# A change to a kernel

A Trainium2 kernel in raw Bass for eight cores. Each change is traced through the code before it is run; then its result is given, and at the end why.

## The inputs

From the reference program:

~~~python
D_MODEL = 1024
BATCH = 8
SEQ = 4096
DEPTH = 1
GLA_HEADS = 4
GLA_DK = 128
GLA_DV = 256
GLA_QK_W = GLA_HEADS * GLA_DK
GLA_V_W = GLA_HEADS * GLA_DV
GATE_RANK = 16
GATE_NORM = 16.0
CHUNK = 64
CONV_W = 1024
CONV_WIDTH = 3
MIX_W = GLA_V_W + CONV_W
SPLITS = [GLA_QK_W, GLA_QK_W, GLA_V_W, GLA_V_W, GATE_RANK, GATE_RANK,
          CONV_W, CONV_W, CONV_W, CONV_W]
IN_W = sum(SPLITS)
EPS = 1e-6
def setup_inputs(seed: int = 0) -> dict:
    key = jax.random.key(seed)
    ks = jax.random.split(key, 14)
    nrm = lambda k_, shp, sc: jax.random.normal(k_, shp, jnp.float32) * sc
    return {
        "x": nrm(ks[0], (BATCH, SEQ, D_MODEL), 1.0),
        "norm_g": 1.0 + nrm(ks[1], (DEPTH, D_MODEL), 0.02),
        "w_in": nrm(ks[2], (DEPTH, D_MODEL, IN_W), D_MODEL ** -0.5),
        "w_gk_f": nrm(ks[3], (DEPTH, GATE_RANK, GLA_QK_W), GATE_RANK ** -0.5),
        "b_gk_f": nrm(ks[4], (DEPTH, GLA_QK_W), 0.1),
        "w_gk_b": nrm(ks[5], (DEPTH, GATE_RANK, GLA_QK_W), GATE_RANK ** -0.5),
        "b_gk_b": nrm(ks[6], (DEPTH, GLA_QK_W), 0.1),
        "gla_norm_g": 1.0 + nrm(ks[7], (DEPTH, GLA_DV), 0.02),
        "conv_w": nrm(ks[8], (DEPTH, CONV_WIDTH, CONV_W), CONV_WIDTH ** -0.5),
        "conv_b": nrm(ks[9], (DEPTH, CONV_W), 0.02),
        "w_out": nrm(ks[10], (DEPTH, MIX_W, D_MODEL), MIX_W ** -0.5),
        "final_g": 1.0 + nrm(ks[11], (D_MODEL,), 0.02),
    }
~~~

## The kernel

This version passes the check below. Parts that the changes do not touch are left out, as marked.

~~~python
import numpy as np
from contextlib import ExitStack
import concourse.bass as bass
import concourse.mybir as mybir
from concourse.bass_utils import run_bass_kernel_spmd
F32 = mybir.dt.float32
BF16 = mybir.dt.bfloat16
I16 = mybir.dt.int16
AF = mybir.ActivationFunctionType
ALU = mybir.AluOpType
D = 1024
KC = 8
NH = 4
IN_W = 7200
EPS = 1e-6
OQ, OK_, OV, OZA, OLR, OB, OC, OH, OZC = 0, 512, 1024, 2048, 3072, 3104, 4128, 5152, 6176
QSCALE = 128.0 ** -0.5
CONV_OFF = (OH, OC, OZC, OB)
CONV_BANK = (2, 3, 0, 1)
def build(S=4096):
    NT = S // 128
    NG = S // 512
    UNITS = KC * NG
    U_END = (NG, 3 * NG, 5 * NG, 8 * NG)
    nc = bass.Bass("TRN2", target_bir_lowering=False, dynamic_dma_scratch_size=8192)
    x_d = nc.dram_tensor("x", [S, D], F32, kind="ExternalInput").ap()
    norm_g_d = nc.dram_tensor("norm_g", [D], F32, kind="ExternalInput").ap()
    w_in_d = nc.dram_tensor("w_in", [D, IN_W], F32, kind="ExternalInput").ap()
    w_gk_f_d = nc.dram_tensor("w_gk_f", [16, 512], F32, kind="ExternalInput").ap()
    b_gk_f_d = nc.dram_tensor("b_gk_f", [512], F32, kind="ExternalInput").ap()
    w_gk_b_d = nc.dram_tensor("w_gk_b", [16, 512], F32, kind="ExternalInput").ap()
    b_gk_b_d = nc.dram_tensor("b_gk_b", [512], F32, kind="ExternalInput").ap()
    gng_d = nc.dram_tensor("gla_norm_g", [256], F32, kind="ExternalInput").ap()
    conv_w_d = nc.dram_tensor("conv_w", [3, D], F32, kind="ExternalInput").ap()
    conv_b_d = nc.dram_tensor("conv_b", [D], F32, kind="ExternalInput").ap()
    w_out_d = nc.dram_tensor("w_out", [2048, D], F32, kind="ExternalInput").ap()
    final_g_d = nc.dram_tensor("final_g", [D], F32, kind="ExternalInput").ap()
    out_d = nc.dram_tensor("out", [S, D], F32, kind="ExternalOutput").ap()
    yT_d = nc.dram_tensor("yT_scratch", [16, 128, S], BF16, kind="Internal").ap()
    t2_d = nc.dram_tensor("t2_scratch", [NH, NG, 128, 1024], F32, kind="Internal").ap()
# ... lines 41 to 44 left out
    fills = [0] * 8
    def number(bank, key):
        fills[bank] += 1
        fill_no[key] = (bank, fills[bank])
    def first_part(h, n):
        lo, hi = 4 * U_END[h], 4 * U_END[h + 1]
        if n < 0:
            return lo
        return min(hi, lo + 2 + n * (hi - lo - 2) // (NT - 1))
    for t in range(NT):
        number(4 + t % 2, ("x", t))
    for g in range(NG):
        number(6, ("lr", g))
        for part in range(4):
            number(CONV_BANK[part], ("conv", 4 * g + part))
    for h in range(NH):
        for j in range(NG + 1):
            if j == 0 and h:
                number(6, ("Y", h * 16 - 1))
            if j < NG:
                r = h * NG + j
                number(0, ("gkf", r))
                number(1, ("gkb", r))
                number(2, ("q", r))
                number(3, ("k", r))
                number(4, ("vz_hi", r))
                number(6, ("vz_lo", r))
            if j:
                r = h * NG + j - 1
                number(0, ("T", r))
                number(1, ("A0", r))
                if j == NG and h < NH - 1:
                    for p in range(first_part(h, -1), first_part(h, 0)):
                        number(CONV_BANK[p % 4], ("conv", p))
                number(0, ("S_hi", r))
                number(1, ("A1", r))
                number(0, ("S_lo", r))
        for n in range(NT):
            if n < NT - 1:
                number(7, ("S", h * NT + n))
            if h < NH - 1:
                for p in range(first_part(h, n), first_part(h, n + 1)):
                    number(CONV_BANK[p % 4], ("conv", p))
            number(4 + n % 2, ("O", h * NT + n))
            if n % 2 and n >= 3:
                number(6, ("Y", h * 16 + (n - 3) // 2))
    number(6, ("Y", NH * 16 - 1))
    for t in range(NT):
        for half in range(2):
            number(2 * (t % 2) + half, ("out", 2 * t + half))
    with ExitStack() as st:
        def sb(name, shape, dt, stack=st, side=None):
            return stack.enter_context(nc.sbuf_tensor(name, shape, dt, side=side))
        def sem(name):
            return st.enter_context(nc.semaphore(name))
        ps = st.enter_context(nc.psum_tensor("ps", [128, 8, 512], F32))
        psh = ps.bitcast(BF16)
        ident = sb("ident", [128, 128], BF16, side="right")
        pmask = sb("pmask", [128, 2, 128], BF16, side="right")
        rm = sb("rm", [128, 512], F32, side="right")
        gcol = sb("gcol", [128, KC], F32, side="right")
        gngc = sb("gngc", [128, 2], F32, side="right")
# ... lines 107 to 114 left out
        Dall = sb("Dall", [128, 2, NT], F32, side="right")
        junk_o = sb("junk_o", [128, 256], BF16, side="right")
        T = [sb("T%d" % i, [128, 256], F32, side="right") for i in range(2)]
        with ExitStack() as p1:
            gexp = sb("gexp", [128, KC, 128], F32, p1, "right")
            junk_x = sb("junk_x", [128, D], BF16, p1, "right")
            xt = [sb("xt%d" % i, [128, D], F32, p1, "right") for i in range(6)]
            xn = [sb("xn%d" % i, [128, D], BF16, p1, "right") for i in range(4)]
        v = sb("v", [128, NT, 256], BF16, side="right")
        sbs = sb("sbs", [128, NT, 256], BF16, side="right")
        qf = sb("qf", [128, S], BF16, side="right")
        qb = sb("qb", [128, S], BF16, side="right")
        ktokf = sb("ktokf", [128, NT, 128], BF16, side="right")
        attm = sb("attm", [128, NT, 128], BF16, side="right")
        with ExitStack() as p4:
            yt = [None, None]
            yt[1] = sb("yt1", [128, 16, 512], BF16, p4)
            yt[0] = sb("yt0", [128, 16, 512], BF16, p4)
            wo = sb("wo", [128, 16, D], BF16, p4)
            r4 = [sb("r4_%d" % i, [128, D], F32, p4) for i in range(3)]
            fg = sb("fg", [128, D], F32, p4)
            x4 = [sb("x4_%d" % i, [128, D], F32, p4) for i in range(3)]
        hT = sb("hT", [128, NG, KC, 512], BF16)
        wc = [sb("wc%d" % i, [128, KC, 4, 128], BF16) for i in range(2)]
        wq = sb("wq", [128, KC, 128], BF16)
        wk = sb("wk", [128, KC, 128], BF16)
        wvz = sb("wvz", [128, KC, 512], BF16)
        with ExitStack() as p5:
            junk_r = sb("junk_r", [128, D], BF16, p5)
        u = [sb("u%d" % i, [128, 514], F32) for i in range(3)]
        ystg = [sb("ystg%d" % i, [128, 2, 512], BF16) for i in range(2)]
        t2r = [sb("t2r%d" % i, [128, 4, 256], F32) for i in range(2)]
        kf = sb("kf", [128, 512], BF16)
        kb = sb("kb", [128, 512], BF16)
        ktokb = sb("ktokb", [128, 4, 128], BF16)
        with ExitStack() as pr:
            sp = sb("sp", [128, 2, 512], F32, pr)
            cum = sb("cum", [128, 2, 512], F32, pr)
            E = sb("E", [128, 2, 512], F32, pr)
            Ei = sb("Ei", [128, 2, 512], F32, pr)
            sg = [sb("sg%d" % i, [128, 2, 256], F32, pr) for i in range(2)]
        with ExitStack() as pf:
            hcs = [sb("hcs%d" % i, [128, 512], F32, pf) for i in range(2)]
            sgz = [sb("sgz%d" % i, [128, 512], F32, pf) for i in range(3)]
            t1 = [sb("t1_%d" % i, [128, 512], F32, pf) for i in range(2)]
            yc = [sb("yc%d" % i, [128, 512], BF16, pf) for i in range(2)]
            sf = [sb("sf%d" % i, [128, 256], BF16, pf) for i in range(4)]
            ytok = [sb("ytok%d" % i, [128, 256], BF16, pf) for i in range(4)]
        with ExitStack() as py:
            y3 = sb("y3", [128, 2, S], BF16, py)
        wst = [r4[0], r4[1], r4[2], fg]
        def wo_at(c):
            return (4, 0, 12, 8)[c // 4] + c % 4
        full_s = [sem("bank%d_filled" % b) for b in range(8)]
        free_s = [sem("bank%d_evacuated" % b) for b in range(8)]
        s_cst, s_ld, s_wg, s_wlr = sem("const_set"), sem("const_loaded"), sem("wg_loaded"), sem("wlr_loaded")
        s_nb, s_gexp = sem("nbias_done"), sem("gexp_done")
        s_x = [sem("x_loaded%d" % i) for i in range(6)]
        s_ss, s_ln, s_rstd, s_xn = sem("sumsq_done"), sem("ln_done"), sem("rstd_done"), sem("xn_done")
        s_wc = [[sem("wc%d_%d_loaded" % (i, j)) for j in range(4)] for i in range(2)]
        s_wq, s_wk, s_wvz = sem("wq_loaded"), sem("wk_loaded"), sem("wvz_loaded")
        s_sgz, s_halo = sem("sgz_steps"), sem("halo_done")
        s_ta, s_tb, s_tc, s_yc = sem("tap1_done"), sem("tap0_done"), sem("tap2_done"), sem("yc_done")
        s_ycst = [sem("yc_stored%d" % i) for i in range(2)]
        s_sp, s_cum, s_E, s_Ei, s_D = sem("sp_done"), sem("cum_done"), sem("E_done"), sem("Ei_done"), sem("Dall_done")
        s_v, s_sg, s_att = sem("v_done"), sem("sg_steps"), sem("att_f_copied")
        s_To, s_sbs, s_sf = sem("odd_bwd_state_done"), sem("sbs_done"), sem("sf_done")
# ... lines 182 to 191 left out
        def full(key):
            bank, no = fill_no[key]
            return full_s[bank], no
        def free(key):
            bank, no = fill_no[key]
            return free_s[bank], no
        def halos_of(i):
            c, g = divmod(i, NG)
            return 16 * c + (2 * g + 3 if g < NG - 1 else 16)
        def stat_cols(i):
            o = 4 * (i % 16)
            return stat[:, o:o + 1], stat[:, o + 1:o + 2], stat[:, o + 2:o + 3]
        def tile_cols(t):
            o = 4 * (t % 4)
            return stat_t[:, o:o + 1], stat_t[:, o + 1:o + 2], stat_t[:, o + 2:o + 3]
        def odd_states(h, n):
            return h * (NT // 2 - 1) + (NT - 1 - n) // 2 + 1
        def group_of(r):
            return NG - 1 - r % NG
        with nc.Block() as block:
            @block.tensor
            def _(e):
                def before(key):
                    bank, no = fill_no[key]
                    if no > 1:
                        e.wait_ge(free_s[bank], no - 1)
                    return bank
                def conv_part(p):
                    i, part = divmod(p, 4)
                    c, g = divmod(i, NG)
                    b = before(("conv", p))
                    if g == 0:
                        e.wait_ge(s_wc[c % 2][part], 16 * (c // 2 + 1))
                    if c == 0 and part == 0:
                        e.wait_ge(*free(("x", 4 * g + 2)))
                        e.wait_ge(*free(("x", 4 * g + 3)))
                    for k in range(KC):
                        ins = e.matmul(ps[:, b, :], lhsT=wc[c % 2][:, k, part, :], rhs=hT[:, g, k, :],
                                       start=(k == 0), stop=(k == KC - 1))
                    ins.then_inc(full_s[b], 1)
# ... lines 232 to 241 left out
                for t in range(NT):
# ... lines 243 to 247 left out
                    if t >= 4:
                        if t % 4 == 0:
                            lowrank(t // 4 - 1)
                        conv_part(t - 4)
                lowrank(NG - 1)
                for p in range(4 * NG - 4, 4 * NG):
                    conv_part(p)
                for h in range(NH):
                    hc = slice(h * 128, (h + 1) * 128)
                    def gates(r):
                        tok = slice(group_of(r) * 512, (group_of(r) + 1) * 512)
                        if r == 0:
                            e.wait_ge(s_wg, 32)
                            e.wait_ge(*free(("lr", NG - 1)))
                        b = before(("gkf", r))
                        e.matmul(ps[:, b, :], lhsT=wg[:, 0, hc], rhs=lrT[:, tok], start=True, stop=True).then_inc(full_s[b], 1)
                        b = before(("gkb", r))
                        e.matmul(ps[:, b, :], lhsT=wg[:, 1, hc], rhs=lrT[:, tok], start=True, stop=True).then_inc(full_s[b], 1)
                    def q_proj(r):
                        b = before(("q", r))
                        if r % NG == 0:
                            e.wait_ge(s_wq, 16 * (h + 1))
                        for k in range(KC):
                            ins = e.matmul(ps[:, b, :], lhsT=wq[:, k, :], rhs=hT[:, group_of(r), k, :], start=(k == 0), stop=(k == KC - 1))
                        ins.then_inc(full_s[b], 1)
                    def k_proj(r):
                        b = before(("k", r))
                        if r % NG == 0:
                            e.wait_ge(s_wk, 16 * (h + 1))
                        for k in range(KC):
                            ins = e.matmul(ps[:, b, :], lhsT=wk[:, k, :], rhs=hT[:, group_of(r), k, :], start=(k == 0), stop=(k == KC - 1))
                        ins.then_inc(full_s[b], 1)
# ... lines 280 to 312 left out
                    def bwd_products(which, r):
                        b = before((which, r))
                        n0 = 4 * group_of(r) + (3 if which == "S_hi" else 1)
                        e.wait_ge(*free(("T", r)))
                        e.wait_ge(s_v, 2 * r + (1 if which == "S_hi" else 2))
                        for j in range(2):
                            n = n0 - j
                            if n:
                                ins = e.matmul(ps[:, b, j * 256:(j + 1) * 256], lhsT=ktokb[:, n % 4, :], rhs=v[:, n, :],
                                               start=True, stop=True)
                        ins.then_inc(full_s[b], 1)
                    def y_transposes(m):
                        b = before(("Y", m))
                        for j2 in range(2):
                            e.wait_ge(*free(("O", 2 * m + j2)))
                        for j2 in range(2):
                            for j in range(2):
                                ins = e.transpose(psh[:, b, j * 256 + j2 * 128:j * 256 + (j2 + 1) * 128],
                                                  ytok[(2 * m + j2) % 4][:, j * 128:(j + 1) * 128], ident[:])
                        ins.then_inc(full_s[b], 1)
                    r0 = h * NG
                    gates(r0)
                    q_proj(r0)
                    k_proj(r0)
                    if h:
                        y_transposes(16 * h - 1)
                    vz_proj("vz_hi", r0)
                    vz_proj("vz_lo", r0)
                    for r in range(r0 + 1, r0 + NG):
                        gates(r)
                        vz_proj("vz_hi", r)
                        key_transposes(r - 1)
                        scores("A0", r - 1)
                        q_proj(r)
                        bwd_products("S_hi", r - 1)
                        scores("A1", r - 1)
                        k_proj(r)
                        bwd_products("S_lo", r - 1)
                        vz_proj("vz_lo", r)
                    r = r0 + NG - 1
                    key_transposes(r)
                    scores("A0", r)
                    if h < NH - 1:
                        conv_part(4 * U_END[h])
                    bwd_products("S_hi", r)
                    scores("A1", r)
                    if h < NH - 1:
                        conv_part(4 * U_END[h] + 1)
                    bwd_products("S_lo", r)
                    def fwd_product(n):
# ... lines 363 to 366 left out
                    def chunk_out(n):
                        i = h * NT + n
                        ch = slice(n * 128, (n + 1) * 128)
                        b = before(("O", i))
                        if n == 0:
                            e.wait_ge(*free(("vz_hi", h * NG + NG - 1)))
                            e.wait_ge(*free(("A1", h * NG + NG - 1)))
                            e.wait_ge(s_sbs, (NT - 1) * (h + 1))
                        e.matmul(ps[:, b, 0:256], lhsT=attm[:, n, :], rhs=v[:, n, :], start=True, stop=False)
                        if n:
                            if n < NT - 1:
                                e.matmul(ps[:, b, 0:256], lhsT=qb[:, ch], rhs=sbs[:, n, :], start=False, stop=False)
                            e.wait_ge(s_sf, h * (NT - 1) + n)
                            e.matmul(ps[:, b, 0:256], lhsT=qf[:, ch], rhs=sf[n % 4][:], start=False, stop=True).then_inc(full_s[b], 1)
                        else:
                            e.matmul(ps[:, b, 0:256], lhsT=qb[:, ch], rhs=sbs[:, n, :], start=False, stop=True).then_inc(full_s[b], 1)
                    def slot(n):
                        if n < NT - 1:
                            fwd_product(n)
                        if h < NH - 1:
                            for p in range(first_part(h, n), first_part(h, n + 1)):
                                conv_part(p)
                        chunk_out(n)
                        if n % 2 and n >= 3:
                            y_transposes(16 * h + (n - 3) // 2)
                    if h < NH - 1:
                        for n in range(NT):
                            slot(n)
                def out_mm(t, half, cs):
                    g, tt = t // 4, t % 4
                    key = ("out", 2 * t + half)
                    if cs[0] == 8:
                        before(key)
                    if cs[0] == 8 and tt == 0 and half == 0:
                        e.wait_ge(s_yt[g % 2], 64 * (g // 2 + 1))
                    b = fill_no[key][0]
                    for c in cs:
                        if t == 0 and half == 0 and c in (8, 12):
                            e.wait_ge(s_wol[(c - 8) // 4], 16)
                        if t == 0 and half == 0 and c == 0:
                            e.wait_ge(s_wos, 8)
                        if c in (6, 7):
# ... lines 409 to 415 left out
                EARLY = list(range(8, 16)) + list(range(6))
                LATE = [6, 7]
                def out_late(t, half):
                    e.wait_ge(*free(("Y", 16 * (NH - 1) + t // 2)))
                    out_mm(t, half, LATE)
# ... lines 421 to 431 left out
                for t in range(2, NT):
                    for half in range(2):
# ... lines 434 to 437 left out
                        elif n == NT:
                            y_transposes(16 * NH - 1)
                        n += 1
            @block.scalar
            def _(e):
                def rms_rstd(i, src, n_elems, junk_ap):
# ... lines 444 to 448 left out
                    e.activation(out=rstd, in_=lnv, func=AF.Exp, scale=-0.5).then_inc(s_rstd, 1)
                def conv_part(p):
                    i, part = divmod(p, 4)
                    if part == 0:
                        e.wait_ge(*full(("conv", p)))
                        if i >= 2:
                            e.wait_ge(*free(("conv", 4 * (i - 2) + 1)))
                        e.activation(out=hcs[i % 2][:], in_=ps[:, CONV_BANK[0], :], func=AF.Copy).then_inc(free_s[CONV_BANK[0]], 1)
                    elif part == 2:
                        s = sgz[i % 3]
                        e.wait_ge(*full(("conv", p)))
                        if i >= 3:
                            e.wait_ge(s_yc, i - 2)
                        e.activation(out=s[:], in_=ps[:, CONV_BANK[2], :], func=AF.Exp, scale=-1.0).then_inc(s_sgz, 1)
                        e.wait_ge(s_sgz, 3 * i + 1)
                        e.activation(out=s[:], in_=s[:], func=AF.Ln, bias=1.0, scale=1.0).then_inc(s_sgz, 1)
                        e.wait_ge(s_sgz, 3 * i + 2)
                        e.activation(out=s[:], in_=s[:], func=AF.Exp, scale=-1.0).then_inc(s_sgz, 1)
                for t in range(NT):
                    e.wait_ge(s_x[t % 6], 16 * (t // 6 + 1))
                    rms_rstd(t, xt[t % 6][:], D, junk_x[:])
                    if t >= 6:
                        conv_part(t - 6)
                    if t >= 6 and t % 4 == 2:
                        g = t // 4 - 1
                        e.wait_ge(*full(("lr", g)))
                        e.activation(out=lrT[:, g * 512:(g + 1) * 512], in_=ps[0:32, 6, :], func=AF.Copy).then_inc(free_s[6], 1)
                for p in range(NT - 6, NT - 4):
                    conv_part(p)
                e.wait_ge(*full(("lr", NG - 1)))
                e.activation(out=lrT[:, S - 512:S], in_=ps[0:32, 6, :], func=AF.Copy).then_inc(free_s[6], 1)
                for p in range(NT - 4, NT):
                    conv_part(p)
                e.wait_ge(s_nb, 1)
                def gate_sp(r):
                    h = r // NG
                    e.wait_ge(*full(("gkf", r)))
                    if r % NG == 0:
                        e.wait_ge(*free(("conv", 4 * (U_END[h] - 1) + 1)))
                    if r:
                        e.wait_ge(s_cum, 2 * r)
                    e.activation(out=sp[:, 0, :], in_=ps[:, 0, :], func=AF.Exp, bias=nbias[:, h:h + 1], scale=-1.0).then_inc(free_s[0], 1)
                    e.wait_ge(*full(("gkb", r)))
                    e.activation(out=sp[:, 1, :], in_=ps[:, 1, :], func=AF.Exp, bias=nbias[:, 4 + h:5 + h], scale=-1.0).then_inc(free_s[1], 1)
                    e.wait_ge(*free(("gkf", r)))
                    e.wait_ge(*free(("gkb", r)))
                    e.activation(out=sp[:], in_=sp[:], func=AF.Ln, bias=1.0, scale=1.0).then_inc(s_sp, 1)
                def decays(r):
                    h = r // NG
                    e.wait_ge(s_cum, 2 * (r + 1))
                    if r:
                        e.wait_ge(*free(("q", r - 1)))
                        e.wait_ge(s_D, 2 * r)
                    e.activation(out=E[:], in_=cum[:], func=AF.Exp, scale=-1.0 / 16).then_inc(s_E, 1)
                    if r:
                        e.wait_ge(*free(("k", r - 1)))
                    if r % NG == 0:
                        for i in range(2):
                            e.wait_ge(s_ycst[i], 8 * U_END[h])
                    e.activation(out=Ei[:], in_=cum[:], func=AF.Exp, scale=1.0 / 16).then_inc(s_Ei, 1)
                def vz_evac(which, r):
                    b, g = (4 if which == "vz_hi" else 6), group_of(r)
                    t0 = 4 * g + (2 if which == "vz_hi" else 0)
                    i = 2 * r + (0 if which == "vz_hi" else 1)
                    s = sg[i % 2]
                    e.wait_ge(*full((which, r)))
                    e.activation(out=v[:, t0:t0 + 2, :], in_=ps[:, b:b + 2, 0:256], func=AF.Copy).then_inc(s_v, 1)
                    e.activation(out=s[:], in_=ps[:, b:b + 2, 256:512], func=AF.Exp, scale=-1.0).then_inc(s_sg, 1)
                    e.wait_ge(s_sg, 3 * i + 1)
                    e.activation(out=s[:], in_=s[:], func=AF.Ln, bias=1.0, scale=1.0).then_inc(s_sg, 1)
                    e.wait_ge(s_sg, 3 * i + 2)
                    e.activation(out=s[:], in_=s[:], func=AF.Exp, scale=-1.0).then_inc(s_sg, 1)
                def score_copy(which, r):
                    n = 4 * group_of(r) + (2 if which == "A1" else 0)
                    e.wait_ge(*full((which, r)))
                    e.activation(out=attm[:, n:n + 2, :], in_=ps[:, 1, 0:256].rearrange("p (j t) -> p j t", j=2), func=AF.Copy).then_inc(s_att, 1)
                def out_rstd(i):
                    e.wait_ge(*full(("O", i)))
                    rms_rstd(NT + i, ps[:, 4 + i % 2, 0:256], 256, junk_o[:])
                for h in range(NH):
                    r0 = h * NG
                    if h:
                        out_rstd(h * NT - 1)
                    gate_sp(r0)
                    decays(r0)
                    vz_evac("vz_hi", r0)
                    for r in range(r0 + 1, r0 + NG):
                        gate_sp(r)
                        vz_evac("vz_lo", r - 1)
# ... lines 538 to 540 left out
                        score_copy("A1", r - 1)
                    r = r0 + NG - 1
                    vz_evac("vz_lo", r)
                    score_copy("A0", r)
                    if h < NH - 1:
                        conv_part(4 * U_END[h])
                    score_copy("A1", r)
                    if h < NH - 1:
                        e.wait_ge(*free(("k", r)))
                        e.wait_ge(s_D, 2 * (r + 1))
                        for n in range(NT):
                            if n:
                                out_rstd(h * NT + n - 1)
                            for p in range(first_part(h, n), first_part(h, n + 1)):
                                conv_part(p)
                def tile_rstd(t):
                    for half in range(2):
# ... lines 558 to 578 left out
            def _(e):
                def conv_part(p):
                    i, part = divmod(p, 4)
                    b = CONV_BANK[part]
                    s = sgz[i % 3]
                    if part:
                        e.wait_ge(*full(("conv", p)))
                    if part == 1:
                        e.wait_ge(*free(("conv", p - 1)))
                        e.tensor_tensor(out=u[i % 3][:, 1:513], in0=ps[:, b, :], in1=hcs[i % 2][:], op=ALU.mult).then_inc(free_s[b], 1)
                    elif part == 2:
                        e.wait_ge(s_sgz, 3 * i + 3)
                        e.tensor_tensor(out=s[:], in0=ps[:, b, :], in1=s[:], op=ALU.mult).then_inc(free_s[b], 1)
                    elif part == 3:
                        e.wait_ge(*free(("conv", p - 1)))
                        e.tensor_tensor(out=s[:], in0=ps[:, b, :], in1=s[:], op=ALU.mult).then_inc(free_s[b], 1)
                        if i % NG:
                            conv_taps(i - 1)
                        if i % NG == NG - 1:
                            conv_taps(i)
                def conv_taps(i):
# ... lines 600 to 606 left out
                    e.scalar_tensor_tensor(out=t[:], in0=w[:, 2:514], scalar=cw[:, 2, c:c + 1], in1=t[:],
                                           op0=ALU.mult, op1=ALU.add).then_inc(s_tc, 1)
                e.wait_ge(s_ld, 96)
                e.tensor_scalar(out=nbias[:], in0=nbias[:], scalar1=-1.0, scalar2=None, op0=ALU.mult).then_inc(s_nb, 1)
                e.wait_ge(s_cst, 4)
                for c in range(KC):
                    e.tensor_scalar(out=gexp[:, c, :], in0=gexp[:, c, :], scalar1=gcol[:, c:c + 1], scalar2=None,
                                    op0=ALU.mult).then_inc(s_gexp, 1)
                e.wait_ge(s_gexp, KC)
                for t in range(NT):
                    e.wait_ge(*full(("x", t)))
                    e.tensor_tensor(out=hT[:, t // 4, :, (t % 4) * 128:(t % 4 + 1) * 128],
                                    in0=psh[:, 4 + t % 2, :].rearrange("p (c t) -> p c t", c=KC),
                                    in1=gexp[:], op=ALU.mult).then_inc(free_s[4 + t % 2], 1)
                    if t >= 5:
                        conv_part(t - 5)
                for p in range(NT - 5, NT):
                    conv_part(p)
                def scans(r):
                    e.wait_ge(s_sp, r + 1)
                    if r % NG == 0:
                        e.wait_ge(s_yc, U_END[r // NG])
                    if r:
                        e.wait_ge(s_Ei, r)
                    e.tensor_tensor_scan(out=cum[:, 0, :], data0=rm[:], data1=sp[:, 0, :], initial=0.0,
                                         op0=ALU.mult, op1=ALU.add).then_inc(s_cum, 1)
                    e.tensor_tensor_scan(out=cum[:, 1, ::-1], data0=rm[:], data1=sp[:, 1, ::-1], initial=0.0,
                                         op0=ALU.mult, op1=ALU.add).then_inc(s_cum, 1)
                def q_decays(r):
                    tok = slice(group_of(r) * 512, (group_of(r) + 1) * 512)
                    e.wait_ge(*full(("q", r)))
                    e.wait_ge(s_E, r + 1)
                    e.scalar_tensor_tensor(out=qf[:, tok], in0=ps[:, 2, :], scalar=QSCALE, in1=E[:, 0, :], op0=ALU.mult, op1=ALU.mult)
                    e.scalar_tensor_tensor(out=qb[:, tok], in0=ps[:, 2, :], scalar=QSCALE, in1=E[:, 1, :],
                                           op0=ALU.mult, op1=ALU.mult).then_inc(free_s[2], 1)
                def k_decays(r):
                    e.wait_ge(*full(("k", r)))
                    e.wait_ge(s_Ei, r + 1)
                    e.tensor_tensor(out=kf[:], in0=ps[:, 3, :], in1=Ei[:, 0, :], op=ALU.mult)
                    e.tensor_tensor(out=kb[:], in0=ps[:, 3, :], in1=Ei[:, 1, :], op=ALU.mult).then_inc(free_s[3], 1)
                def key_copies(r):
                    g = group_of(r)
                    e.wait_ge(*full(("T", r)))
                    e.tensor_copy(out=ktokb[:], in_=psh[:, 0, 0:512].rearrange("p (j d) -> p j d", j=4))
                    e.tensor_copy(out=ktokf[:, 4 * g:4 * g + 4, :],
                                  in_=psh[:, 0, 512:1024].rearrange("p (j d) -> p j d", j=4)).then_inc(free_s[0], 1)
                def score_merge(which, r):
                    n = 4 * group_of(r) + (2 if which == "A1" else 0)
                    e.wait_ge(s_att, 2 * r + (2 if which == "A1" else 1))
                    e.copy_predicated(out=attm[:, n:n + 2, :], mask=pmask[:].bitcast(I16),
                                      data=ps[:, 1, 256:512].rearrange("p (j t) -> p j t", j=2)).then_inc(free_s[1], 1)
                def z_gate(which, r):
                    g = group_of(r)
                    b, j = (4, 2) if which == "vz_hi" else (6, 0)
                    i = 2 * r + (0 if which == "vz_hi" else 1)
                    e.wait_ge(s_sg, 3 * i + 3)
                    if which == "vz_hi" and g < NG - 2:
                        e.wait_ge(s_t2st[g % 2], 16 * (3 * (r // NG) + (NG - 1 - g) // 2))
                    e.tensor_tensor(out=t2r[g % 2][:, j:j + 2, :], in0=ps[:, b:b + 2, 256:512], in1=sg[i % 2][:], op=ALU.mult).then_inc(free_s[b], 1)
                def bwd_states(which, r):
                    h, g = r // NG, group_of(r)
                    n0 = 4 * g + (3 if which == "S_hi" else 1)
                    e.wait_ge(*full((which, r)))
                    for j in range(2):
                        n = n0 - j
                        if n == 0:
                            continue
                        done = h * (NT - 1) + (NT - 1 - n)
                        src = ps[:, 0, j * 256:(j + 1) * 256]
                        last = (s_To, free_s[0])[j if n > 1 else 1]
                        if n == NT - 1:
                            if h:
                                e.wait_ge(s_sf, h * (NT - 1))
                            e.tensor_copy(out=T[n % 2][:], in_=src).then_inc(last, 1)
                            continue
                        if n <= NT - 3:
                            e.wait_ge(s_sbs, done - 1)
                        if j:
                            e.wait_ge(s_To, odd_states(h, n + 1))
                        else:
                            e.wait_ge(*free(("S_hi", r) if which == "S_lo" else ("S_lo", r - 1)))
                            e.wait_ge(s_D, 2 * (r + 1))
                        e.scalar_tensor_tensor(out=T[n % 2][:], in0=T[(n + 1) % 2][:], scalar=Dall[:, 1, n + 1:n + 2],
                                               in1=src, op0=ALU.mult, op1=ALU.add).then_inc(last, 1)
                def y_evac(m):
                    h, m1 = divmod(m, 16)
                    g = m1 // 2
                    i = h * NG + g
                    e.wait_ge(*full(("Y", m)))
                    src = psh[:, 6, 0:512].rearrange("p (j t) -> p j t", j=2)
                    if h == NH - 1:
                        e.tensor_copy(out=y3[:, :, m1 * 256:(m1 + 1) * 256], in_=src).then_inc(free_s[6], 1)
                    else:
                        if m1 % 2 == 0 and i >= 2:
                            e.wait_ge(s_yst[i % 2], 16 * (i // 2))
                        e.tensor_copy(out=ystg[i % 2][:, :, (m1 % 2) * 256:(m1 % 2 + 1) * 256], in_=src).then_inc(free_s[6], 1)
                def fwd_state(h, n):
                    i = h * NT + n
                    e.wait_ge(*full(("S", i)))
                    if n == 0:
                        e.wait_ge(s_sbs, (NT - 1) * (h + 1))
                        e.tensor_copy(out=T[0][:], in_=ps[:, 7, 0:256]).then_inc(free_s[7], 1)
                        return
                    if n >= 2:
                        e.wait_ge(s_sf, h * (NT - 1) + n - 1)
                    e.wait_ge(*free(("S", i - 1)))
                    e.scalar_tensor_tensor(out=T[n % 2][:], in0=T[(n + 1) % 2][:], scalar=Dall[:, 0, n - 1:n],
                                           in1=ps[:, 7, 0:256], op0=ALU.mult, op1=ALU.add).then_inc(free_s[7], 1)
                def y_gate(i):
                    h, n = divmod(i, NT)
                    g = n // 4
                    e.wait_ge(s_rstd, NT + i + 1)
                    if n % 4 == 0 and g >= 2:
                        e.wait_ge(s_t2ld[g % 2], 16 * (3 * h + g // 2))
                    if i >= 4:
                        e.wait_ge(*full(("Y", (i - 4) // 2)))
                    e.scalar_tensor_tensor(out=ytok[i % 4][:], in0=ps[:, 4 + i % 2, 0:256], scalar=stat_cols(NT + i)[2],
                                           in1=t2r[g % 2][:, n % 4, :], op0=ALU.mult, op1=ALU.mult).then_inc(free_s[4 + i % 2], 1)
                e.wait_ge(s_cst, 9)
                for h in range(NH):
                    r0 = h * NG
                    if h:
                        y_evac(16 * h - 2)
                        y_gate(h * NT - 1)
                    scans(r0)
                    if h:
                        y_evac(16 * h - 1)
                    q_decays(r0)
                    k_decays(r0)
                    z_gate("vz_hi", r0)
                    for r in range(r0 + 1, r0 + NG):
                        scans(r)
                        key_copies(r - 1)
                        score_merge("A0", r - 1)
                        z_gate("vz_lo", r - 1)
                        q_decays(r)
                        bwd_states("S_hi", r - 1)
                        k_decays(r)
                        bwd_states("S_lo", r - 1)
                        z_gate("vz_hi", r)
                        score_merge("A1", r - 1)
                    r = r0 + NG - 1
                    key_copies(r)
                    score_merge("A0", r)
                    z_gate("vz_lo", r)
                    bwd_states("S_hi", r)
                    score_merge("A1", r)
                    if h < NH - 1:
                        conv_part(4 * U_END[h] + 1)
                    bwd_states("S_lo", r)
                    if h < NH - 1:
                        for n in range(NT):
                            if n < NT - 1:
                                fwd_state(h, n)
                            p0, p1 = first_part(h, n), first_part(h, n + 1)
                            for p in range(p0, p1):
                                conv_part(p)
                                if p == p0 and n:
                                    y_gate(h * NT + n - 1)
                            if p0 == p1 and n:
                                y_gate(h * NT + n - 1)
                            if n % 2 == 0 and n >= 4:
                                y_evac(16 * h + (n - 4) // 2)
                def slot(n):
                    if n < NT - 1:
                        fwd_state(NH - 1, n)
                    if n:
                        y_gate((NH - 1) * NT + n - 1)
                    if n % 2 == 0 and n >= 4:
                        y_evac(16 * (NH - 1) + (n - 4) // 2)
                def resid(t, half):
                    hs = slice(half * 512, (half + 1) * 512)
                    if half == 0:
                        e.wait_ge(s_x4[t % 3], 16 * (t // 3 + 1))
                        if t >= 3:
                            e.wait_ge(s_out[t % 3], 16 * (t // 3))
                    e.wait_ge(*full(("out", 2 * t + half)))
                    b = 2 * (t % 2) + half
                    e.tensor_tensor(out=r4[t % 3][:, hs], in0=ps[:, b, :], in1=x4[t % 3][:, hs], op=ALU.add).then_inc(free_s[b], 1)
                def final(t):
                    e.wait_ge(s_trstd, t + 1)
# ... lines 788 to 815 left out
            def _(e):
# ... lines 817 to 846 left out
                e.dma_start(out=wg[16:32, 1, :], in_=w_gk_b_d).then_inc(s_wg, 16)
                def conv_part(p):
                    i, part = divmod(p, 4)
                    c, g = divmod(i, NG)
                    if part == 1:
                        e.wait_ge(*free(("conv", p)))
                        w = u[i % 3]
                        if g:
                            prev = u[(i - 1) % 3]
                            e.tensor_copy(out=w[:, 0:1], in_=prev[:, 512:513]).then_inc(s_halo, 1)
                            e.tensor_copy(out=prev[:, 513:514], in_=w[:, 1:2]).then_inc(s_halo, 1)
                        else:
                            e.memset(w[:, 0:1], 0.0).then_inc(s_halo, 1)
                        if g == NG - 1:
                            e.memset(w[:, 513:514], 0.0).then_inc(s_halo, 1)
                        if i >= 2:
                            e.wait_ge(s_yc, i - 1)
                        e.tensor_scalar(out=t1[i % 2][:], in0=w[:, 1:513], scalar1=cw[:, 1, c:c + 1], scalar2=cb[:, c:c + 1],
                                        op0=ALU.mult, op1=ALU.add).then_inc(s_ta, 1)
                    elif part == 3:
                        if g:
                            conv_end(i - 1)
                        if g == NG - 1:
                            conv_end(i)
                def conv_end(i):
                    e.wait_ge(s_tc, i + 1)
                    if i >= 2:
                        e.wait_ge(s_ycst[i % 2], 16 * (i // 2))
                    e.tensor_tensor(out=yc[i % 2][:], in0=t1[i % 2][:], in1=sgz[i % 3][:], op=ALU.mult).then_inc(s_yc, 1)
                e.wait_ge(s_ld, 96)
                for t in range(NT):
# ... lines 878 to 886 left out
                    if t >= 6:
                        conv_part(t - 6)
                for p in range(NT - 6, NT):
                    conv_part(p)
                def decay_ends(r):
                    g = group_of(r)
                    e.wait_ge(s_E, r + 1)
                    e.tensor_copy(out=Dall[:, 0, 4 * g:4 * g + 4], in_=E[:, 0, 127:512:128]).then_inc(s_D, 1)
                    e.tensor_copy(out=Dall[:, 1, 4 * g:4 * g + 4], in_=E[:, 1, 0:512:128]).then_inc(s_D, 1)
                def bwd_casts(which, r):
                    g = group_of(r)
                    n0 = 4 * g + (3 if which == "S_hi" else 1)
                    e.wait_ge(s_D, 2 * (r + 1))
                    for n in (n0, n0 - 1):
                        if n == 0:
                            continue
                        if n % 2 and n > 1:
                            e.wait_ge(s_To, odd_states(r // NG, n))
                        else:
# ... lines 906 to 915 left out
                def load_wo(j):
                    e.wait_ge(*full(("vz_lo", (NH - 1) * NG + j)))
                    c = 8 + 4 * j
                    e.dma_start(out=wo[:, wo_at(c):wo_at(c) + 4, :], in_=w_out_v[:, c:c + 4, :]).then_inc(s_wol[j], 16)
# ... lines 920 to 925 left out
                for h in range(NH):
                    r0 = h * NG
                    decay_ends(r0)
                    for r in range(r0 + 1, r0 + NG):
                        j = r - r0
                        decay_ends(r)
                        if h == NH - 1:
                            if j in (1, 2):
                                load_wo(j - 1)
                            if j in (3, 4):
                                scale_wo(j - 3)
                        bwd_casts("S_hi", r - 1)
                        bwd_casts("S_lo", r - 1)
                    r = r0 + NG - 1
                    bwd_casts("S_hi", r)
                    if h < NH - 1:
                        conv_part(4 * U_END[h] + 1)
                    bwd_casts("S_lo", r)
                    if h < NH - 1:
                        load_qkvz(h + 1)
                        for n in range(NT):
                            if n < NT - 1:
                                fwd_cast(h, n)
                            for p in range(first_part(h, n), first_part(h, n + 1)):
                                conv_part(p)
                                c = p // (4 * NG)
                                if p % (4 * NG) == 6 and c + 1 < KC:
                                    load_wc(c + 1)
                def store_out(t):
                    e.wait_ge(s_fin, t + 1)
                    e.dma_start(out=out_d[t * 128:(t + 1) * 128, :], in_=r4[t % 3][:]).then_inc(s_out[t % 3], 16)
# ... lines 957 to 971 left out
            def _(e):
                def load_x(t):
                    if t >= 6:
                        e.wait_ge(s_xn, t - 5)
                    e.dma_start(out=xt[t % 6][:], in_=x_d[t * 128:(t + 1) * 128, :]).then_inc(s_x[t % 6], 16)
# ... lines 977 to 984 left out
                def store_yc(i):
                    c, g = divmod(i, NG)
                    e.wait_ge(s_yc, i + 1)
                    e.dma_start(out=yT_v[:, 8 + c, g * 512:(g + 1) * 512], in_=yc[i % 2][:]).then_inc(s_ycst[i % 2], 16)
                def store_after(p):
                    i, part = divmod(p, 4)
                    if part == 3 and i % NG:
                        store_yc(i - 1)
                    if part == 3 and i % NG == NG - 1:
                        store_yc(i)
                for t in range(3, NT):
# ... lines 996 to 1000 left out
                def store_t2(r):
                    h, g = r // NG, group_of(r)
                    e.wait_ge(*free(("vz_hi", r)))
                    e.wait_ge(*free(("vz_lo", r)))
                    e.dma_start(out=t2_d[h, g], in_=t2r[g % 2][:].rearrange("p t v -> p (t v)")).then_inc(s_t2st[g % 2], 16)
                def load_t2(h, g):
                    for j2 in range(2):
                        e.wait_ge(*free(("O", h * NT + 4 * (g - 2) + 2 + j2)))
                    e.wait_ge(s_t2st[g % 2], 48 * (h + 1))
                    e.dma_start(out=t2r[g % 2][:].rearrange("p t v -> p (t v)"), in_=t2_d[h, g]).then_inc(s_t2ld[g % 2], 16)
                def store_y(m):
                    h, g = m // 16, m % 16 // 2
                    i = h * NG + g
                    e.wait_ge(*free(("Y", m)))
                    e.dma_start(out=yT_v[:, 2 * h:2 * h + 2, g * 512:(g + 1) * 512], in_=ystg[i % 2][:]).then_inc(s_yst[i % 2], 16)
# ... lines 1016 to 1022 left out
                def load_yt(g):
                    if g == 0:
                        for i in range(2):
                            e.wait_ge(s_ycst[i], 8 * UNITS)
                            e.wait_ge(s_yst[i], 8 * (NH - 1) * NG)
                    if g < 2:
# ... lines 1029 to 1034 left out
                def load_x4(t):
                    if t >= 3:
                        for half in range(2):
                            e.wait_ge(*free(("out", 2 * (t - 3) + half)))
                    e.dma_start(out=x4[t % 3][:], in_=x_d[t * 128:(t + 1) * 128, :]).then_inc(s_x4[t % 3], 16)
                for h in range(NH):
                    r0 = h * NG
                    if h:
                        store_y(16 * h - 1)
                    if h == NH - 1:
                        stage_w_out(0)
                    for r in range(r0, r0 + NG - 2):
                        store_t2(r)
                        if h == NH - 1 and r == r0 + 3:
                            stage_w_out(1)
                    if h < NH - 1:
                        for n in range(NT):
                            if n % 4 == 0 and 4 <= n < NT - 4:
                                load_t2(h, n // 4 + 1)
                            for p in range(first_part(h, n - 1), first_part(h, n)):
                                store_after(p)
                            if n % 4 == 2 and n >= 6:
                                store_y(16 * h + (n - 4) // 2)
                        for p in range(first_part(h, NT - 1), first_part(h, NT)):
                            store_after(p)
                load_yt(0)
# ... lines 1061 to 1069 left out
                for t in range(2, NT):
                    for half in range(2):
                        if n % 4 == 0 and n < NT - 4:
                            load_t2(NH - 1, n // 4 + 1)
                        n += 1
                    if t + 1 < NT:
                        load_x4(t + 1)
                    if t % 4 == 0 and t // 4 + 1 < NG and t >= 4:
                        load_yt(t // 4 + 1)
    return nc
_NC_CACHE = {}
def kernel(x, norm_g, w_in, w_gk_f, b_gk_f, w_gk_b, b_gk_b, gla_norm_g, conv_w, conv_b, w_out, final_g):
    x = np.asarray(x, dtype=np.float32)
    B, S, _ = x.shape
    if S not in _NC_CACHE:
# ... lines 1085 to 1100 left out
~~~

## The check

Each version is built for the chip and then run in the instruction-level simulator with its race detector on. The run must end, and the outputs must be finite and agree with the reference within bounds. A version can fail by a data race, a semaphore race, a deadlock, NaN or inf, wrong values, a read of memory that it has not written, or a refusal by the build. The simulator fills memory that was never written with NaN and refuses most reads of bytes that still belong to an earlier tile.

## Change 1, to the kernel above

~~~diff
--- before.py
+++ after.py
@@ -60,6 +60,7 @@
     for h in range(NH):
         for j in range(NG + 1):
             if j == 0 and h:
+                number(6, ("Y", h * 16 - 2))
                 number(6, ("Y", h * 16 - 1))
             if j < NG:
                 r = h * NG + j
@@ -86,7 +87,7 @@
                 for p in range(first_part(h, n), first_part(h, n + 1)):
                     number(CONV_BANK[p % 4], ("conv", p))
             number(4 + n % 2, ("O", h * NT + n))
-            if n % 2 and n >= 3:
+            if n % 2 and n >= 3 and (n < NT - 1 or h == NH - 1):
                 number(6, ("Y", h * 16 + (n - 3) // 2))
     number(6, ("Y", NH * 16 - 1))
     for t in range(NT):
@@ -141,7 +142,6 @@
         wvz = sb("wvz", [128, KC, 512], BF16)
         with ExitStack() as p5:
             junk_r = sb("junk_r", [128, D], BF16, p5)
-        u = [sb("u%d" % i, [128, 514], F32) for i in range(3)]
         ystg = [sb("ystg%d" % i, [128, 2, 512], BF16) for i in range(2)]
         t2r = [sb("t2r%d" % i, [128, 4, 256], F32) for i in range(2)]
         kf = sb("kf", [128, 512], BF16)
@@ -155,6 +155,7 @@
             sg = [sb("sg%d" % i, [128, 2, 256], F32, pr) for i in range(2)]
         with ExitStack() as pf:
             hcs = [sb("hcs%d" % i, [128, 512], F32, pf) for i in range(2)]
+            u = [sb("u%d" % i, [128, 514], F32, pf) for i in range(3)]
             sgz = [sb("sgz%d" % i, [128, 512], F32, pf) for i in range(3)]
             t1 = [sb("t1_%d" % i, [128, 512], F32, pf) for i in range(2)]
             yc = [sb("yc%d" % i, [128, 512], BF16, pf) for i in range(2)]
@@ -331,8 +332,10 @@
                                                   ytok[(2 * m + j2) % 4][:, j * 128:(j + 1) * 128], ident[:])
                         ins.then_inc(full_s[b], 1)
                     r0 = h * NG
+                    q_proj(r0)
                     gates(r0)
-                    q_proj(r0)
+                    if h:
+                        y_transposes(16 * h - 2)
                     k_proj(r0)
                     if h:
                         y_transposes(16 * h - 1)
@@ -387,7 +390,7 @@
                             for p in range(first_part(h, n), first_part(h, n + 1)):
                                 conv_part(p)
                         chunk_out(n)
-                        if n % 2 and n >= 3:
+                        if n % 2 and n >= 3 and (n < NT - 1 or h == NH - 1):
                             y_transposes(16 * h + (n - 3) // 2)
                     if h < NH - 1:
                         for n in range(NT):
@@ -499,12 +502,11 @@
                     if r:
                         e.wait_ge(*free(("q", r - 1)))
                         e.wait_ge(s_D, 2 * r)
+                    if r % NG == 0:
+                        e.wait_ge(s_yc, U_END[h])
                     e.activation(out=E[:], in_=cum[:], func=AF.Exp, scale=-1.0 / 16).then_inc(s_E, 1)
                     if r:
                         e.wait_ge(*free(("k", r - 1)))
-                    if r % NG == 0:
-                        for i in range(2):
-                            e.wait_ge(s_ycst[i], 8 * U_END[h])
                     e.activation(out=Ei[:], in_=cum[:], func=AF.Exp, scale=1.0 / 16).then_inc(s_Ei, 1)
                 def vz_evac(which, r):
                     b, g = (4 if which == "vz_hi" else 6), group_of(r)
@@ -625,7 +627,7 @@
                 def scans(r):
                     e.wait_ge(s_sp, r + 1)
                     if r % NG == 0:
-                        e.wait_ge(s_yc, U_END[r // NG])
+                        e.wait_ge(s_tc, U_END[r // NG])
                     if r:
                         e.wait_ge(s_Ei, r)
                     e.tensor_tensor_scan(out=cum[:, 0, :], data0=rm[:], data1=sp[:, 0, :], initial=0.0,
@@ -667,6 +669,7 @@
                     h, g = r // NG, group_of(r)
                     n0 = 4 * g + (3 if which == "S_hi" else 1)
                     e.wait_ge(*full((which, r)))
+                    e.wait_ge(s_D, 2 * (r + 1))
                     for j in range(2):
                         n = n0 - j
                         if n == 0:
@@ -685,7 +688,6 @@
                             e.wait_ge(s_To, odd_states(h, n + 1))
                         else:
                             e.wait_ge(*free(("S_hi", r) if which == "S_lo" else ("S_lo", r - 1)))
-                            e.wait_ge(s_D, 2 * (r + 1))
                         e.scalar_tensor_tensor(out=T[n % 2][:], in0=T[(n + 1) % 2][:], scalar=Dall[:, 1, n + 1:n + 2],
                                                in1=src, op0=ALU.mult, op1=ALU.add).then_inc(last, 1)
                 def y_evac(m):
@@ -726,8 +728,8 @@
                 for h in range(NH):
                     r0 = h * NG
                     if h:
+                        y_gate(h * NT - 1)
                         y_evac(16 * h - 2)
-                        y_gate(h * NT - 1)
                     scans(r0)
                     if h:
                         y_evac(16 * h - 1)
@@ -739,8 +741,8 @@
                         key_copies(r - 1)
                         score_merge("A0", r - 1)
                         z_gate("vz_lo", r - 1)
+                        bwd_states("S_hi", r - 1)
                         q_decays(r)
-                        bwd_states("S_hi", r - 1)
                         k_decays(r)
                         bwd_states("S_lo", r - 1)
                         z_gate("vz_hi", r)
@@ -758,15 +760,12 @@
                         for n in range(NT):
                             if n < NT - 1:
                                 fwd_state(h, n)
-                            p0, p1 = first_part(h, n), first_part(h, n + 1)
-                            for p in range(p0, p1):
-                                conv_part(p)
-                                if p == p0 and n:
-                                    y_gate(h * NT + n - 1)
-                            if p0 == p1 and n:
-                                y_gate(h * NT + n - 1)
                             if n % 2 == 0 and n >= 4:
                                 y_evac(16 * h + (n - 4) // 2)
+                            if n:
+                                y_gate(h * NT + n - 1)
+                            for p in range(first_part(h, n), first_part(h, n + 1)):
+                                conv_part(p)
                 def slot(n):
                     if n < NT - 1:
                         fwd_state(NH - 1, n)
~~~

### Trace

1. The hunks in order.
 - Numbering: `("Y", h*16-2)` is numbered on bank 6 at the next head's j==0; the n=NT-1 numbering is kept only for h=NH-1.
 - `u` (3 × 2056 B) leaves the base stack and goes into `pf` after `hcs`.
 - PE head start: q_proj, gates, Y(16h-2), k_proj, Y(16h-1). The slot skips its n=31 transpose for h<3.
 - Act `decays`: gains `s_yc >= U_END[h]` before E and loses the `s_ycst` waits before Ei.
 - DVE `scans`: `s_yc` becomes `s_tc`.
 - DVE `bwd_states`: the `s_D` wait moves to the front.
 - DVE order: y_gate(hNT-1) before y_evac(16h-2); S_hi(r-1) before q_decays(r); in the slot, y_evac, y_gate, then the conv parts.

2. Fill numbers against PE order, bank 6. NT=32. For head h<3, n=3..29 gives Y(16h+0..13), and n=31 (Y 16h+14) is skipped in both places. The next head numbers 16(h+1)-2 and 16(h+1)-1, then vz_lo(r0). PE issues Y-2, Y-1, vz_hi, vz_lo, in the same order. Head 3 keeps n=31, then `("Y", 63)`. q is on bank 2 and the gates on banks 0 and 1, so swapping them reorders no bank. q_proj(0) moves ahead of the lr wait; it reads hT, whose `free(("x",...))` waits are already in PE's c==0 conv parts. Numbering agrees.

3. Space. `pr` is 4×4096+2×2048 = 20480 B. Old `pf` was 4096+6144+4096+2048+2048+2048 = 20480. New `pf` is 26648. The base loses 6168, and 26648-6168 = 20480, so the left peak stays level, apart from any alignment rounding, which applied to `u` before too. All starts stay multiples of 4, and the Trainium skill asks element alignment of an SBUF operand.

4. New overlay, as offsets in the shared region.
 - pr: sp 0, cum 4096, E 8192, Ei 12288, sg0 16384, sg1 18432.
 - pf, before any alignment rounding: hcs 0, u0 4096, u1 6152, u2 8208, sgz0 10264, sgz1 12312, sgz2 14360, t1_0 16408, t1_1 18456, yc 20504, sf 22552, ytok 24600.
 - So u lies on cum and E, sgz on E, Ei and the head of sg0, and t1 on sg.

5. Entry to the recurrence: may scans write cum after only `s_tc`? cum covers u0 and most of u1. `s_tc` is raised by the last tap, which reads `w[:, 2:514]`. The GpSimd accesses to u are the halos and tap1. conv_taps is partly left out, so its waits are not printed; `halos_of` exists for the halo count, and tap2's `in1=t[:]` accumulates onto t1, which GpSimd made while reading u. sgz no longer touches cum, and t1 does not touch it. Closed on the printed dependency.

6. Does Act hold E, Ei and sg back? `e.wait_ge(s_yc, U_END[h])` comes before E. conv_end reads t1 and sgz and then raises `s_yc`, itself after `s_tc`; so u2, all sgz and all t1 are finished. Ei and vz_evac's sg follow on Act after that wait. The removed `s_ycst` wait guarded yc lying under Ei; yc now starts past the end of pr, and conv_end still waits `s_ycst` for its own buffer. Closed.

7. Exit, first conv write: `conv_part(4*U_END[h]+1)` on DVE, i = 8, 24, 40, giving u2, u0, u1. u2 covers E[:,0] and part of E[:,1]. Who still reads E? q_decays(r), earlier on this queue and covered by the wait on `full(("S_hi", r))`, since PE's scores had waited `free(("q", r))`; and GpSimd's decay_ends(r), which raises `s_D` to 2(r+1). `bwd_states("S_hi", r)` precedes the conv part and begins with `e.wait_ge(s_D, 2 * (r + 1))`. Closed. For u0 and u1 the readers of cum are Act's E and Ei; k_decays(r) waited `s_Ei >= r+1`. Closed.

8. t1_0 over sg0 and the head of sg1: GpSimd's tap1 writes after `free(("conv", p))`, a DVE increment placed after both z_gate(r). VectorE is a strict FIFO in the Trainium skill, and z_gate had waited for Act's `s_sg` 3i+3. Closed.

9. sgz2 over Ei[:,1] and the head of sg0: Act's part 2 waits `free(("k", r))`, `s_D`, and `full(("conv", p))`. That fill is on bank 0 after S_lo(r), so PE needed free(S_lo, r), which DVE raises after z_gate vz_hi(r). Closed, and the same holds for sgz0 and sgz1.

10. Other aliases. y3 takes 0..16384 and only in head 3; it meets the same pr buffers as before. junk_r (2048 B) used to lie over u0 and now lies over ystg0. Its users are in tile_rstd, left out; the final phase follows load_yt(0), which waits `s_yst` at 8·3·8 = 192, i.e. all 12 stores of each parity. Closed through s_yt and the out matmuls. yt..x4 total 94208 B, equal to hT..wvz, so `p4` never reaches the moved base.

11. Head-start cycle? PE: Y(16h-2) needs Y(16h-3) evacuated (DVE n=30) and O local 28, 29 gated (n=30 at the latest). Y(16h-1) needs y_evac(16h-2) and O 31 gated. DVE y_gate(hNT-1) needs out_rstd, Act's first work in the head, and full(Y, 16h-3). y_evac(16h-2) then needs PE, which has passed q_proj, gates and Y-2 without scans. Act's gate_sp needs gates, issued before both transposes. No cycle.

12. Slot order: DVE iteration n needs O(n-1) before its conv parts. PE slot n-1 needs conv fills p-4; slots hold 2 parts (62/31) or 3 to 4 (94/31), so p-4 lies in slot n-2 or earlier. Act runs out_rstd(n-1) before its conv parts of n; its `s_yc` i-2 reaches seven parts back, at most slot n-1. y_evac(m) at n=2m+4 needs PE slot n-1, whose O needs the gate of n-3. No cycle. ytok: y_gate(32h) waits full(Y,16h-2), which read ytok 0 and 1; y_gate(32h-1) waits full(Y,16h-3), which read 2 and 3. Closed.

13. S_hi(r-1) before q_decays(r): PE's S_hi needs T(r-1) copied and `s_v`; q_proj(r) ahead of it needs q(r-1) freed an iteration earlier. For n=27 the `s_sbs` wait is for the cast of T at n=29, in S_lo of the previous group, before GpSimd's decay_ends(r). `s_D` 2r comes from decay_ends(r-1). No dependence on q_decays(r). Closed.

14. No fault found. The riskiest new access is DVE's write of u2 over E while GpSimd may be copying the decay ends; the leading `s_D` wait in bwd_states closes it. The residue is the unseen waits in conv_taps and tile_rstd. The forecast is a pass.

Verdict before the run: it passes the check (chance of passing: 86 in 100).

### Result

The version passed the check. It also gave the right result on a Trainium2 chip.

## Why change 1 passed

A near version failed with a data race:

~~~text
RaceCondition: Single-core race (core 0)
READ(Dall) without proper synchronization with prior op WRITE(Dall) which is Pool instruction #94, but this READ is only synchronized with Pool instructions through #92.
Prior Instruction I-14720 :  PL TensorCopy out=[dt.float32@Dall_set+60:[[64, 128], [1, 4]]] in=[dt.float32@E_set+512:[[1024, 128], [128, 4]]]  update:S[Dall_done]++1
[cut]
~~~

From that version to this one:

~~~diff
--- before.py
+++ after.py
@@ -670,4 +670,5 @@
                     n0 = 4 * g + (3 if which == "S_hi" else 1)
                     e.wait_ge(*full((which, r)))
+                    e.wait_ge(s_D, 2 * (r + 1))
                     for j in range(2):
                         n = n0 - j
@@ -688,5 +689,4 @@
                         else:
                             e.wait_ge(*free(("S_hi", r) if which == "S_lo" else ("S_lo", r - 1)))
-                            e.wait_ge(s_D, 2 * (r + 1))
                         e.scalar_tensor_tensor(out=T[n % 2][:], in0=T[(n + 1) % 2][:], scalar=Dall[:, 1, n + 1:n + 2],
                                                in1=src, op0=ALU.mult, op1=ALU.add).then_inc(last, 1)
~~~

The rule, from the code: every read of `Dall` must follow the Pool copies in `decay_ends`, and `s_D` counts them. The message shows the detector enforcing it.

The change puts `bwd_states("S_hi", r - 1)` ahead of `q_decays(r)`. In the kernel before the change, `q_decays(r)` waited `s_E` at r + 1, and Act issued that E only after `e.wait_ge(s_D, 2 * r)`. So `decay_ends(r - 1)` was ordered before S_hi by that chain. The move removes it, and S_hi needs its own wait.

In the near version the wait stood in the `else` under `if j:`. For a head's first group, j = 0 has n = 31: it copies to `T` and leaves through `continue`. Then j = 1 has n = 30, takes the `s_To` branch, and reads `Dall[:, 1, 31]` without waiting on `s_D`. In every other group j = 0 meets the wait first.

The message fits. Element 60 of `Dall` with count 4 is `Dall[:, 1, 28:32]`, the second copy of group 7, Pool #94; the reader was ordered only through #92. The reader's line is cut, but the two versions differ only in where this VectorE wait stands, and the only read of `Dall` that the move newly puts behind it is the one at n = 30. The passing version waits `e.wait_ge(s_D, 2 * (r + 1))` before the j loop, which covers n = 30.

The trace in hindsight. The forecast was right. Step 13 examined the decisive move and noted that `s_D` 2r comes from `decay_ends(r-1)`, but it treated the move mainly as a question of cycles and of `s_sbs`. It did not reach the n = 31 `continue` or the n = 30 read, nor name the old chain through `s_E`. Steps 7 and 14 credited the leading wait with guarding u2 over E; for the last group the old wait at j = 0 did that already. Step 7 is loose by a few bytes: by the layout of step 4, `u2` starts a little above 8192, so the first bytes of `E[:, 0]` lie under the tail of `u1`, and the same waits order that write. Steps 5 and 10 leaned on lines left out, in `conv_taps` and `tile_rstd`. The pass clears the trace's remaining doubts for the simulator, and the chip run gave the right result.

To carry over. When a block is moved ahead of another on the same queue, list the semaphore chains the skipped block supplied, and check that a replacement wait is reached on every branch, including a first trip that leaves by `continue`.
